# A change to a kernel

A Trainium2 kernel in Tile for eight cores. Each change is traced through the code before it is run; then its result is given, and at the end why.

## The inputs

From the reference program:

~~~python
D_MODEL = 2048
BATCH = 1
SEQ = 256
DEPTH = 2
N_A_LAYERS = DEPTH // 2
N_B_LAYERS = DEPTH - N_A_LAYERS
NSA_HEADS = 16
NSA_KV_HEADS = 4
NSA_GROUP = NSA_HEADS // NSA_KV_HEADS
NSA_HEAD_DIM = D_MODEL // NSA_HEADS
CMP_BLOCK = 32
CMP_STRIDE = 16
CMP_HIDDEN = 4 * NSA_HEAD_DIM
SEL_BLOCK = 64
SEL_TOPK = 16
WINDOW = 512
FORCE_SCORE = 1.0e4
NSA_IN_COLS = NSA_HEADS * NSA_HEAD_DIM + 6 * NSA_KV_HEADS * NSA_HEAD_DIM + 3 * NSA_HEADS
DIFF_HEADS = 16
DIFF_KV_HEADS = 4
DIFF_GROUP = DIFF_HEADS // DIFF_KV_HEADS
DIFF_HEAD_DIM = D_MODEL // (2 * DIFF_HEADS)
DIFF_KV_COLS = DIFF_KV_HEADS * 2 * DIFF_HEAD_DIM * 2
D_FF = 4 * D_MODEL
ROPE_THETA = 500000.0
ROPE_FRACTION = 4
Q_BLOCK = 128
NORM_EPS = 1e-6
kernel_name = "yoco_nsa_diffattn_hybrid"
_drawn_inputs = setup_float32
def setup_float32(seed: int = 0) -> dict:
    key = jax.random.key(0)
    ks = jax.random.split(key, 20)
    f32 = jnp.float32
    nrm = lambda k, shape, s: jax.random.normal(k, shape, f32) * s
    dk, d = NSA_HEAD_DIM, DIFF_HEAD_DIM
    return {
        "x": nrm(ks[0], (BATCH, SEQ, D_MODEL), 1.0),
        "attn_norm_g": 1.0 + nrm(ks[1], (DEPTH, D_MODEL), 0.02),
        "mlp_norm_g": 1.0 + nrm(ks[2], (DEPTH, D_MODEL), 0.02),
        "final_norm_g": 1.0 + nrm(ks[3], (D_MODEL,), 0.02),
        "nsa_w_in": nrm(ks[4], (N_A_LAYERS, D_MODEL, NSA_IN_COLS), D_MODEL ** -0.5),
        "nsa_cmp_pos": nrm(ks[5], (N_A_LAYERS, 2, CMP_BLOCK, dk), 0.1),
        "nsa_cmp_w1": nrm(ks[6], (N_A_LAYERS, 2, CMP_BLOCK * dk, CMP_HIDDEN), (CMP_BLOCK * dk) ** -0.5),
        "nsa_cmp_w2": nrm(ks[7], (N_A_LAYERS, 2, CMP_HIDDEN, dk), CMP_HIDDEN ** -0.5),
        "nsa_w_out": nrm(ks[8], (N_A_LAYERS, D_MODEL, D_MODEL), D_MODEL ** -0.5),
        "kv_norm_g": 1.0 + nrm(ks[9], (D_MODEL,), 0.02),
        "kv_w_shared": nrm(ks[10], (D_MODEL, DIFF_KV_COLS), D_MODEL ** -0.5),
        "diff_w_q": nrm(ks[11], (N_B_LAYERS, D_MODEL, 2 * DIFF_HEADS * d), D_MODEL ** -0.5),
        "diff_lambda": nrm(ks[12], (N_B_LAYERS, 4, d), 0.1),
        "diff_subln_g": 1.0 + nrm(ks[13], (N_B_LAYERS, 2 * d), 0.02),
        "diff_w_out": nrm(ks[14], (N_B_LAYERS, DIFF_HEADS * 2 * d, D_MODEL), D_MODEL ** -0.5),
        "mlp_w_up": nrm(ks[15], (DEPTH, D_MODEL, D_FF), D_MODEL ** -0.5),
        "mlp_w_down": nrm(ks[16], (DEPTH, D_FF, D_MODEL), D_FF ** -0.5),
    }
def setup_float32(seed=0):
    import zlib
    import numpy as np
    out = dict(_drawn_inputs(seed))
    spreads = {}
    factors = {'attn_norm_g': 6.256, 'final_norm_g': 2.935, 'kv_norm_g': 6.159, 'diff_subln_g': 7.152}
    for name, (base, spread) in spreads.items():
        noise = np.random.default_rng([zlib.crc32(name.encode()), seed]).standard_normal(out[name].shape)
        drawn = base * np.exp(spread * noise) if base else spread * noise
        out[name] = __import__('jax').numpy.asarray(drawn.astype(out[name].dtype))
    for name, factor in factors.items():
        out[name] = (out[name] * factor).astype(out[name].dtype)
    return out
def setup_inputs():
    return {k: jnp.asarray(v).astype(jnp.bfloat16) for k, v in setup_float32(0).items()}
~~~

## The kernel

This version passes the check below. Parts that the changes do not touch are left out, as marked.

~~~python
import math
from contextlib import ExitStack
import ml_dtypes
import numpy as np
import concourse.bass as bass
from concourse import mybir
BF = mybir.dt.bfloat16
F32 = mybir.dt.float32
FH = mybir.dt.float16
ALU = mybir.AluOpType
ACTF = mybir.ActivationFunctionType
AX = mybir.AxisListType
ENG = mybir.EngineType
S = 256
D = 2048
EPS = 1e-6
NEG = -1.0e30
LAMBDA_INIT = 0.8 - 0.6 * math.exp(-0.3 * 1)
GROUPS = [list(range(8))]
AG = "R p f -> S p R f"
def input_shard_spec():
    c8 = ("core_a", "core_b", "hbm")
# ... lines 23 to 37 left out
    half = rot // 2
# ... lines 39 to 52 left out
def kernel(tc, ins, outs):
    nc = tc.nc
    out = outs[0]
    V, A, G, PE = nc.vector, nc.scalar, nc.gpsimd, nc.tensor
    pid = nc.partition_id()
    hh = pid // 2
    jj = pid % 2
    ra, ca, sa = rope_consts(128, 1)
    rb, cb, sb = rope_consts(64, 2)
# ... lines 62 to 69 left out
    tab_d = nc.inline_tensor(tab.astype(np.float16), name="rope_tab")
    cm_d = nc.inline_tensor(cm.reshape(128, 64).astype(ml_dtypes.bfloat16), name="cmp_mask")
    with tc.sbuf_pool(name="main", bufs=1) as mp, \
# ... lines 73 to 77 left out
        K = 1024
        def mt(shape, name, off, dt=BF):
            return mp.tile(shape, dt, name=name, offset=off)
# ... lines 81 to 83 left out
        up1 = mt([128, 16, 1024], "up1", 32 * K)
        xt = mt([128, 2, 2048], "xt", 64 * K)
        xT = mt([128, 16, 256], "xT", 72 * K, FH)
        E = mt([128, 8, 3, 256], "E", 80 * K, FH)
# ... lines 88 to 93 left out
        def st_tile(name, n, shape=None):
            return sp.tile(shape or [128, n], F32, name=name)
        def sb(name, shape, dt=BF):
            return sp.tile(shape, dt, name=name)
        def rot(name, shape, dt, tag, bufs):
            return sp.tile(shape, dt, name=name, tag=tag, bufs=bufs)
        phase = ExitStack()
        ph = phase.enter_context(tc.sbuf_pool(name="attn1", bufs=1))
        def pb(name, shape, dt=BF, **kw):
            return ph.tile(shape, dt, name=name, **kw)
        chain = []
        SYNC = mybir.DependencyInfo(mybir.DependencyClass.Sync, mybir.DependencyReason.DATA)
        def load(dst, src, depth=3):
            d = nc.sync.dma_start(out=dst, in_=src)
            if gate_on[0] is not None:
                tc.add_manual_dep(d.ins, gate_on[0].ins.name, SYNC, reason="load after send")
                gate_on[0] = None
            if depth and len(chain) >= depth:
                tc.add_manual_dep(d.ins, chain[-depth].ins.name, SYNC, reason="load depth")
            chain.append(d)
            return d
        gate_on = [None]
        x = ins["x"][0]
        ga = pb("ga", [64, 128])
        nc.sync.dma_start(out=ga[0:32, :], in_=ins["attn_norm_g"].rearrange("l (k p) -> (l k) p", p=128))
        nc.sync.dma_start(out=ga[32:48, :], in_=ins["kv_norm_g"].rearrange("(k p) -> k p", p=128))
        for b in range(2):
            nc.sync.dma_start(out=xt[:, b, :], in_=x[b * 128:(b + 1) * 128, :])
        nc.sync.dma_start(out=ga[48:52, :], in_=ins["mlp_norm_g"].rearrange("l (j p) -> (l j) p", p=128))
        nc.sync.dma_start(out=ga[52:53, :], in_=ins["diff_subln_g"][:, :])
        A.preload_act_table_set("natural_log_exp_and_others")
        win = ins["nsa_w_in"][0]
        wkv_src = win[:, bass.ds(pid * 384 + 2048, 384)].rearrange("(k p) n -> p k n", p=128)
        for i in range(4):
            load(wkv[:, 4 * i:4 * i + 4, :], wkv_src[:, 4 * i:4 * i + 4, :], depth=0)
        wq_src = win[:, bass.ds(pid * 256, 256)].rearrange("(k p) n -> p k n", p=128)
        for i in range(4):
            load(wq[:, 4 * i:4 * i + 4, :], wq_src[:, 4 * i:4 * i + 4, :])
        tabs = sb("tabs", [128, 1280], FH)
        load(tabs[:], tab_d[:, :])
        pos = pb("pos", [8, 128])
        load(pos[:], ins["nsa_cmp_pos"][0, 0])
        def load_up(dst, layer, part=range(8)):
            src = ins["mlp_w_up"][layer].rearrange("(k p) n -> p k n", p=128)
            for i in part:
                kk = [(0, 4), (2, 6), (8, 12), (10, 14), (1, 5), (3, 7), (9, 13), (11, 15)][i]
                sl = slice(kk[0], kk[1] + 1, 4)
                load(dst[:, sl, :], src[:, sl, :])
        def load_dn(dst, layer):
            src = ins["mlp_w_down"][layer].rearrange("(r m p) n -> p r m n", m=8, p=128)
            dv = dst[:].rearrange("p (r m) n -> p r m n", m=8)
            for m in range(8):
                load(dv[:, :, m, :], src[:, :, m, :])
        ident = sb("ident", [128, 128], FH)
        identf = sb("identf", [128, 128], F32)
        onesf = sb("onesf", [128, 128], F32)
        onesb = sb("onesb", [128, 128])
        caus = sb("caus", [128, 128])
        epsc = sb("epsc", [128, 1], F32)
        wsrc = sb("wsrc", [128, 256])
        V.memset(wsrc[:], 0.0)
        V.memset(epsc[:], EPS)
# ... lines 156 to 158 left out
        G.affine_select(out=identf[:], in_=identf[:], compare_op=ALU.not_equal, fill=1.0, base=0,
                        pattern=[[-1, 128]], channel_multiplier=1)
        V.tensor_copy(ident[:], identf[:])
        identb = sb("identb", [128, 128])
        V.tensor_copy(identb[:], identf[:])
        G.memset(caus[:], 0.0)
        G.affine_select(out=caus[:], in_=caus[:], compare_op=ALU.is_ge, fill=NEG, base=0,
                        pattern=[[-1, 128]], channel_multiplier=1)
        RA, CA, SA = tabs[:, 0:128], tabs[:, 128:384], tabs[:, 384:640]
        RB, CB, SB = tabs[:, 640:768], tabs[:, 768:1024], tabs[:, 1024:1280]
        c4 = pb("c4", [128, 5, 240], FH)
        V.memset(c4[:], 0.0)
        def acc(name):
            return pa.tile([128, 512], F32, name=name, tag="acc")
        def tmp(name, shape=(128, 512), dt=F32):
            return pt.tile(list(shape), dt, name=name, tag="tmp")
        def mm(o, l, r, start, stop):
            return PE.matmul(o, l, r, start=start, stop=stop, skip_group_check=True)
        def warm(n):
            w_ = tmp("warm")
            for _ in range(n):
                mm(w_[:, 0:256], wsrc[:, 0:128], wsrc[:], True, True)
        warm(14)
        def rsqrt_ms(dst, ss, n):
            ln = wk.tile(list(dst.shape), F32, name="ln", tag=f"ln{dst.shape[-1]}")
            A.activation(ln[:], ss, ACTF.Ln, bias=epsc[:, 0:1], scale=1.0 / n)
            A.activation(dst, ln[:], ACTF.Exp, scale=-0.5)
        def row_bcast(name, col):
            dg = wk.tile([128, 2, 128], F32, name="dg", tag="dg")
            for b in range(2):
                V.tensor_scalar(dg[:, b, :], identf[:], col[:, b:b + 1], None, op0=ALU.mult)
            ps = tmp("rbc")
            for b in range(2):
                PE.matmul(ps[:, b * 128:(b + 1) * 128], onesf[:], dg[:, b, :], start=True, stop=True)
            r = rot(name, [128, 256], F32, "rsb", 2)
            V.tensor_copy(r[:], ps[:, 0:256])
            return r
        ss0 = st_tile("ss0", 2)
        rs0 = st_tile("rs0", 2)
        def square0(b):
            junk = mt([128, 2048], f"junk{b}", (120 + 4 * b) * K)
            A.activation(junk[:], xt[:, b, :], ACTF.Square, accum_out=ss0[:, b:b + 1])
        xps = [tmp(f"xps{kq}", (128, 4, 256), BF) for kq in range(4)]
        for b in range(2):
            if b == 1:
                gps = pa.tile([128, 64], BF, name="gps", tag="acc")
                PE.transpose(gps[:, 0:53], ga[0:53, :], identb[0:53, 0:53])
                gT = sb("gT", [128, 64], F32)
                V.tensor_copy(gT[:, 0:53], gps[:, 0:53])
                g_a0, g_a1, g_kv = gT[:, 0:16], gT[:, 16:32], gT[:, 32:48]
                subg = st_tile("subg", 1)
                V.tensor_scalar(subg[:], gT[:, 52:53], 1.0 - LAMBDA_INIT, None, op0=ALU.mult)
            for kq in range(4):
                for i in range(4):
                    k = kq * 4 + i
                    PE.transpose(xps[kq][:, i, b * 128:(b + 1) * 128], xt[:, b, k * 128:(k + 1) * 128], identb[:])
        square0(0)
        for i in range(4):
            A.activation(xT[:, 4 + i, :], xps[1][:, i, :], ACTF.Copy, scale=g_a0[:, 4 + i:5 + i])
        square0(1)
        for kq in (0, 2, 3):
            V.tensor_tensor(xT[:, kq * 4:kq * 4 + 4, :], xps[kq][:],
                            g_a0[:, kq * 4:kq * 4 + 4].unsqueeze(2).to_broadcast([128, 4, 256]), op=ALU.mult)
        rsqrt_ms(rs0[:], ss0[:], D)
        nrs0 = st_tile("nrs0", 2)
        kvp = [acc(f"kvp{s}") for s in range(3)]
        for k in range(12):
            for s in range(3):
                mm(kvp[s][:, 0:256], wkv[:, k, s * 128:(s + 1) * 128], xT[:, k, :], k == 0, False)
        rsb0 = row_bcast("rsb0", rs0)
        V.tensor_scalar(nrs0[:], rs0[:], -1.0, None, op0=ALU.mult)
        for s in range(3):
            for k in range(12, 16):
                mm(kvp[s][:, 0:256], wkv[:, k, s * 128:(s + 1) * 128], xT[:, k, :], False, k == 15)
        HP = pb("HP", [128, 8, 244], FH)
        STG = [st_tile(f"stg{i}", 0, [128, 8, 2]) for i in range(3)]
        def bcast(cc, sem, dst, src):
            cc.remote_dma_broadcast_einops(dst, src, remote_sem=sem, repeat=AG)
            cc.wait_inc(sem, 16, acquire=[dst])
        def rope(dst_list, src, rm, cmat, smat, ps_name):
            rp = tmp(ps_name)
            mm(rp[:, 0:256], rm, src, True, True)
            u = pb("ru", [128, 256], FH, tag="ru", bufs=2)
            v = pb("rv", [128, 256], FH, tag="rv", bufs=2)
            V.tensor_tensor(u[:], rp[:, 0:256], smat, op=ALU.mult)
            V.tensor_tensor(v[:], src, cmat, op=ALU.mult)
            for dst, lo, hi in dst_list:
                V.tensor_tensor(dst[lo:hi, :], u[lo:hi, :], v[lo:hi, :], op=ALU.add)
        def scores(unit, ql, kr, den):
            a, b = unit
            nk = 128 * (b + 1)
            ps = tmp(f"sc{a}{b}", (128, 2, 256))
            mm(ps[:, :, b * 128:(b + 1) * 128], identb[:], caus[:].unsqueeze(1).to_broadcast([128, 2, 128]), True, False)
            for i in range(2):
                mm(ps[:, i, 0:nk], ql[i][:, b * 128:(b + 1) * 128], kr[i][:, 0:nk], False, True)
            nm = pb("nm", [128, 2], F32, tag="nm", bufs=4)
            V.tensor_reduce(nm[:], ps[:, :, 0:nk], axis=AX.X, op=ALU.max, negate=True)
            p = pb("p", [128, 2, 256], FH, tag="p", bufs=4)
            for i in range(2):
                A.activation(p[:, i, 0:nk], ps[:, i, 0:nk], ACTF.Exp, bias=nm[:, i:i + 1], accum_out=den[:, b, i:i + 1])
            return p
        def recip(den, mul):
            rd = pb("rd", [128, 2, 2], F32, tag="rd", bufs=2)
            V.reciprocal(rd[:], den[:])
            V.tensor_tensor(rd[:], rd[:], mul, op=ALU.mult)
            return rd
        def diag(rd, b):
            dg = pb("dgm", [128, 2, 128], FH, tag="dgm", bufs=4)
            for i in range(2):
                V.tensor_scalar(dg[:, i, :], ident[:], rd[:, b, i:i + 1], None, op0=ALU.mult)
            return dg
        with tc.collective(replica_groups=GROUPS, sems=9, stream="a",
                           shared_outs=[E[:], HP[:], OG1[0][:], OG1[1][:], X1G[0][:], X1G[1][:], STG[0][:]]) as cc:
            for s in range(3):
                kvs = wk.tile([128, 256], FH, name="kvs", tag="kvs", bufs=3)
                V.tensor_tensor(kvs[:], kvp[s][:, 0:256], rsb0[:], op=ALU.mult)
                bcast(cc, cc.sems[s], E[:, :, s, :], kvs[:])
            gate_on[0] = cc.last_trigger
            w1_src = ins["nsa_cmp_w1"][0, 0].rearrange("(l p) n -> p l n", p=128)
            for i in range(2):
                load(w1[:, 4 * i:4 * i + 4, :], w1_src[:, 4 * i:4 * i + 4, :])
            wg = pb("wg", [128, 16, 6])
            load(wg[:], win[:, bass.ds(pid * 6 + 5120, 6)].rearrange("(k p) n -> p k n", p=128))
            xo = pb("xo", [128, 2, 256])
            load(xo[:], x[:, bass.ds(pid * 256, 256)].rearrange("(b p) n -> p b n", p=128))
            CM = pb("CM", [128, 64])
            load(CM[:], cm_d[:, :])
            w2 = pb("w2", [128, 2, 4, 128])
            load(w2[:], ins["nsa_cmp_w2"][0].rearrange("j (p c) d -> p j c d", c=4))
            Ev = E[:].rearrange("p r s f -> p (r s) f")
            E4 = Ev.rearrange("p (t h) f -> p t h f", h=4)
            q = pb("q", [128, 2, 256], FH)
            qr = pb("qr", [128, 2, 256], FH)
            qp = [acc("qp0"), tmp("qp1")]
            for k in range(16):
                for a in range(2):
                    mm(qp[a][:, 0:256], wq[:, k, a * 128:(a + 1) * 128], xT[:, k, :], k == 0, k == 15)
            for a in range(2):
                V.scalar_tensor_tensor(q[:, a, :], qp[a][:, 0:256], 128.0 ** -0.5, rsb0[:], op0=ALU.mult, op1=ALU.mult)
            pps = tmp("pps", (128, 8), BF)
            PE.transpose(pps[:], pos[:], identb[0:8, 0:8])
            A.copy(c4[:, 4, 0:8], pps[:])
            rp = tmp("rq")
            mm(rp[:], RA, q[:], True, True)
            ru = pb("ru", [128, 2, 256], FH, tag="ru", bufs=2)
            rv = pb("rv", [128, 2, 256], FH, tag="rv", bufs=2)
            two = [128, 2, 256]
            V.tensor_tensor(rv[:], q[:], CA.unsqueeze(1).to_broadcast(two), op=ALU.mult)
            V.tensor_tensor(ru[:], rp[:].rearrange("p (a b) -> p a b", a=2), SA.unsqueeze(1).to_broadcast(two), op=ALU.mult)
            V.tensor_tensor(qr[:], ru[:], rv[:], op=ALU.add)
            G.tensor_copy(c4[:, 0:4, 0:232], Ev[:, bass.ds(jj * 4, 4), bass.ds(hh * 8, 232)])
            krb = pb("krb", [128, 2, 256], FH)
            rp = tmp("rk")
            ksw = E4[:, 2:6:2, bass.ds(hh, 1), :].rearrange("p t o f -> p t (o f)")
            vsw = E4[:, 3:6:2, bass.ds(hh, 1), :].rearrange("p t o f -> p t (o f)")
            mm(rp[:], RA, ksw, True, True)
            vps = tmp("vps", (128, 2, 2, 128), FH)
            for i in range(2):
                for kb in range(2):
                    PE.transpose(vps[:, i, kb, :], vsw[:, i, kb * 128:(kb + 1) * 128], ident[:])
            vv = pb("vv", [128, 2, 2, 128], FH)
            ru = pb("ru", [128, 2, 256], FH, tag="ru", bufs=2)
            rv = pb("rv", [128, 2, 256], FH, tag="rv", bufs=2)
            V.tensor_tensor(rv[:], ksw, CA.unsqueeze(1).to_broadcast(two), op=ALU.mult)
            V.tensor_tensor(ru[:], rp[:].rearrange("p (a b) -> p a b", a=2), SA.unsqueeze(1).to_broadcast(two), op=ALU.mult)
            V.tensor_tensor(krb[:], ru[:], rv[:], op=ALU.add)
            A.copy(vv[:], vps[:])
            krl = [krb[:, i, :] for i in range(2)]
            units = [(0, 0), (0, 1), (1, 0), (1, 1)]
            dens = [pb(f"den{a}", [128, 2, 2], F32) for a in range(2)]
            ps_ = [scores(u, [qr[:, u[0], :]] * 2, krl, dens[u[0]]) for u in units]
            hps = tmp("hps", (128, 4, 80))
            for l in range(8):
                for c in range(4):
                    mm(hps[:, c, 0:75], w1[:, l, c::4], c4[:, :, l:l + 225:16], l == 0 and c == 0, l == 7)
            hp_ = pb("hp_", [128, 4, 61], FH)
            V.tensor_copy(hp_[:], hps[:, :, 0:61])
            bcast(cc, cc.sems[3], HP[:], hp_[:].rearrange("p c n -> p (c n)"))
            gate_on[0] = cc.last_trigger
            lamv = sb("lamv", [128, 4, 64])
            load(lamv[:], ins["diff_lambda"][0].rearrange("a b -> (a b)").unsqueeze(0).to_broadcast([128, 256]).rearrange("p (a b) -> p a b", a=4))
            gF = sb("gF", [128, 256])
            load(gF[:], ins["final_norm_g"][:].unsqueeze(0).to_broadcast([128, 256]))
            load(wo1[:], ins["nsa_w_out"][0].rearrange("(k p) n -> p k n", p=128))
            load_up(up1, 0, range(3))
            gp = tmp("gp", (128, 2, 8))
            for b in range(2):
                for k in range(16):
                    mm(gp[:, b, 0:6], xT[:, k, b * 128:(b + 1) * 128], wg[:, k, :], k == 0, k == 15)
            gate = st_tile("gate", 0, [128, 2, 6])
            for b in range(2):
                V.tensor_scalar(gate[:, b, :], gp[:, b, 0:6], nrs0[:, b:b + 1], 80.0, op0=ALU.mult, op1=ALU.min)
            A.activation(gate[:], gate[:], ACTF.Exp)
            V.tensor_scalar(gate[:], gate[:], 1.0, None, op0=ALU.add)
            V.reciprocal(gate[:], gate[:])
            gv = gate[:].rearrange("p b (a g) -> p a b g", g=3)
            x0 = rot("x0", [128, 2, 256], F32, "xn", 2)
            xps = pa.tile([128, 2, 256], BF, name="xops", tag="acc")
            for j in range(2):
                for b in range(2):
                    PE.transpose(xps[:, j, b * 128:(b + 1) * 128], xo[:, b, j * 128:(j + 1) * 128], identb[:])
            A.copy(x0[:], xps[:])
            x0g = rot("x0g", [128, 2, 256], F32, "xg", 1)
            for j in range(2):
                A.activation(x0g[:, j, :], x0[:, j, :], ACTF.Copy, scale=gT[:, 48 + j:49 + j])
            ops = [acc(f"ops{a}") for a in range(2)]
            def nsa_t(n, rd):
                a, b = units[n]
                p = ps_[n]
                dg = diag(rd, b)
                tp = tmp("tp", (128, 2, 2, 128))
                for i in range(2):
                    for kb in range(b + 1):
                        mm(tp[:, i, kb, :], p[:, i, kb * 128:(kb + 1) * 128], dg[:, i, :], True, True)
                pT = pb("pT", [128, 2, 2, 128], FH, tag="pT", bufs=2)
                (A.copy if n % 2 else V.tensor_copy)(pT[:, :, 0:b + 1, :], tp[:, :, 0:b + 1, :])
                return n, pT
            def nsa_pv(n, pT):
                a, b = units[n]
                for i in range(2):
                    for kb in range(b + 1):
                        mm(ops[a][:, b * 128:(b + 1) * 128], vv[:, i, kb, :], pT[:, i, kb, :],
                           b == 0 and i == 0 and kb == 0, False)
            rd = recip(dens[0], gv[:, 0, :, 1:3])
            t0 = nsa_t(0, rd)
            t1 = nsa_t(1, rd)
            nsa_pv(*t0)
            hid = acc("hid").rearrange("p (j c n) -> p j c n", j=2, c=16)[:, :, 0:4, 0:15]
            HPv = HP[:].rearrange("p r (c n) -> p r c n", c=4)
            for r in range(8):
                mm(hid[:, r % 2], ident[:], HPv[:, r, :, bass.ds(hh * 15, 15)], r == 0, False)
                mm(hid[:, r % 2], ident[:], HPv[:, r, :, 60:61].to_broadcast([128, 4, 15]), False, r >= 6)
            h2 = pb("h2", [128, 2, 4, 15], F32)
            hT = pb("hT", [128, 2, 4, 15], FH)
            A.activation(h2[:], hid, ACTF.Square)
            V.tensor_scalar(h2[:], h2[:], 0.044715, 1.0, op0=ALU.mult, op1=ALU.add)
            V.tensor_tensor(h2[:], h2[:], hid, op=ALU.mult)
            V.tensor_scalar(h2[:], h2[:], -27.0, None, op0=ALU.max)
            A.activation(h2[:], h2[:], ACTF.Exp, scale=-2.0 * math.sqrt(2.0 / math.pi))
            A.activation(h2[:], h2[:], ACTF.Ln, bias=onesf[:, 0:1])
            A.activation(h2[:], h2[:], ACTF.Exp, scale=-1.0)
            rd = recip(dens[1], gv[:, 1, :, 1:3])
            t2 = nsa_t(2, rd)
            nsa_pv(*t1)
            V.tensor_tensor(hT[:], h2[:], hid, op=ALU.mult)
            kvc = tmp("kvc")
            for c in range(4):
                mm(kvc[:, 0:15], w2[:, 0, c, :], hT[:, 0, c, :], c == 0, False)
            for c in range(4):
                mm(kvc[0:15, 128:256], hT[:, 1, c, :], w2[:, 1, c, :], False, c == 3)
            t3 = nsa_t(3, rd)
            kcT = pb("kcT", [128, 15], FH)
            V.tensor_copy(kcT[:], kvc[:, 0:15])
            vc = pb("vc", [16, 128], FH)
            A.copy(vc[0:15, :], kvc[0:15, 128:256])
            scp = acc("scp").rearrange("p (a b) -> p a b", b=16)[:, 0:4, :]
            mm(scp.rearrange("p a b -> p (a b)"), identb[:], CM[:], True, False)
            for u, (a, b) in enumerate(units):
                mm(scp[:, u, 0:15], q[:, a, b * 128:(b + 1) * 128], kcT[:], False, True)
            nsa_pv(*t2)
            nsa_pv(*t3)
            mc = st_tile("mc", 4)
            sc = pb("scs", [128, 4, 16], F32)
            Pc = pb("Pc", [128, 4, 16], FH)
            V.tensor_reduce(mc[:], scp, axis=AX.X, op=ALU.max)
            V.tensor_tensor(sc[:], scp, mc[:].unsqueeze(2).to_broadcast([128, 4, 16]), op=ALU.subtract)
            A.activation(sc[:], sc[:], ACTF.Exp)
            V.tensor_reduce(mc[:], sc[:], axis=AX.X, op=ALU.add)
            V.reciprocal(mc[:], mc[:])
            V.tensor_tensor(mc[:].rearrange("p (a b) -> p a b", a=2), mc[:].rearrange("p (a b) -> p a b", a=2),
                            gv[:, :, :, 0], op=ALU.mult)
            V.tensor_tensor(Pc[:], sc[:], mc[:].unsqueeze(2).to_broadcast([128, 4, 16]), op=ALU.mult)
            pcp = tmp("pcp", (16, 4, 128), FH)
            for u in range(4):
                PE.transpose(pcp[:, u, :], Pc[:, u, :], ident[:])
            pcT = pb("pcT", [16, 4, 128], FH)
            V.tensor_copy(pcT[:, 0:2, :], pcp[:, 0:2, :])
            A.copy(pcT[:, 2:4, :], pcp[:, 2:4, :])
            for a in range(2):
                for b in range(2):
                    mm(ops[a][:, b * 128:(b + 1) * 128], vc[0:15, :], pcT[0:15, a * 2 + b, :], False, True)
                os_ = pb("os", [128, 256], FH, tag="os", bufs=2)
                V.tensor_copy(os_[:], ops[a][:, 0:256])
                bcast(cc, cc.sems[4 + a], OG1[a][:], os_[:])
            gate_on[0] = cc.last_trigger
            load_up(up1, 0, range(3, 8))
            warm(12)
            def out_proj(wo, og, xprev, xg, sends, gcol, xname):
                ps = [acc(f"op_{xname}{j}") for j in range(2)]
                for R in range(8):
                    for j in range(2):
                        mm(ps[j][:, 0:256], wo[:, 2 * R, j * 128:(j + 1) * 128], og[0][:, R, :], R == 0, False)
                for j in range(2):
                    for R in range(8):
                        mm(ps[j][:, 0:256], wo[:, 2 * R + 1, j * 128:(j + 1) * 128], og[1][:, R, :], False, R == 7)
                return emit_res(ps, xprev, xg, sends, gcol, xname)
            def emit_res(ps, xprev, xg, sends, gcol, xname):
                xn = rot(xname, [128, 2, 256], F32, "xn", 2)
                for j in range(2):
                    s_ = wk.tile([128, 256], BF, name="xs", tag="xs")
                    if gcol is None:
                        V.tensor_tensor(s_[:], ps[j][:, 0:256], xprev[:, j, :], op=ALU.add)
                    else:
                        V.scalar_tensor_tensor(s_[:], ps[j][:, 0:256], gcol[:, j:j + 1], xg[:, j, :], op0=ALU.mult, op1=ALU.add)
                    sends[j](s_)
                    V.tensor_tensor(xn[:, j, :], ps[j][:, 0:256], xprev[:, j, :], op=ALU.add)
                return xn
            def emit_stats(xn, send):
                sp_ = tmp("stp", (128, 8))
                for j in range(2):
                    sq = wk.tile([128, 256], BF, name="sq", tag="sq")
                    A.activation(sq[:], xn[:, j, :], ACTF.Square)
                    for b in range(2):
                        mm(sp_[:, b:b + 1], sq[:, b * 128:(b + 1) * 128], onesb[:, 0:1], j == 0 and b == 0, j == 1)
                s_ = wk.tile([128, 2], F32, name="sts", tag="sts")
                A.copy(s_[:], sp_[:, 0:2])
                send(s_)
            def rs_from(stg, name):
                tot = wk.tile([128, 2], F32, name="tot", tag="tot")
                V.tensor_reduce(tot[:], stg[:].rearrange("p r b -> p b r"), axis=AX.X, op=ALU.add)
                rs = st_tile(name, 2)
                rsqrt_ms(rs[:], tot[:], D)
                return rs
            x1 = out_proj(wo1, OG1, x0, x0g,
                          [lambda s_, j=j: bcast(cc, cc.sems[6 + j], X1G[j][:], s_[:]) for j in range(2)],
                          gT[:, 48:50], "x1")
            emit_stats(x1, lambda s_: bcast(cc, cc.sems[8], STG[0][:], s_[:]))
            gate_on[0] = cc.last_trigger
        dn1 = mt([128, 64, 256], "dn1", 64 * K)
        load_dn(dn1, 0)
        def mlp_up(layer, up, xg, stg, cc, H):
            ps = [acc(f"up{layer}_{i}") for i in range(4)]
            def reg(m):
                return ps[m % 4][:, (m // 4) * 256:(m // 4) * 256 + 256]
            warm(10)
            for m in range(8):
                for R in range(8):
                    mm(reg(m), up[:, 2 * R, m * 128:(m + 1) * 128], xg[0][:, R, :], m < 4 and R == 0, False)
            rs = rs_from(stg, f"rsm{layer}")
            rb_ = None
            for m in range(8):
                for R in range(8):
                    mm(reg(m), up[:, 2 * R + 1, m * 128:(m + 1) * 128], xg[1][:, R, :], False, R == 7)
                if rb_ is None:
                    rb_ = row_bcast(f"rsmb{layer}", rs)
                w_ = wk.tile([128, 256], F32, name="w_", tag="w_")
                V.scalar_tensor_tensor(w_[:], reg(m), 0.0, rb_[:], op0=ALU.max, op1=ALU.mult)
                h_ = wk.tile([128, 256], BF, name="h_", tag="h_", bufs=3)
                A.activation(h_[:], w_[:], ACTF.Square)
                bcast(cc, cc.sems[m], H[:, m, :, :], h_[:])
        phase.close()
        ph = phase.enter_context(tc.sbuf_pool(name="mlp1", bufs=1))
        H1 = ph.tile([128, 8, 8, 256], BF, name="H1")
        with tc.collective(replica_groups=GROUPS, sems=8, stream="b", shared_outs=[H1[:]]) as cb_:
            mlp_up(0, up1, X1G, STG[0], cb_, H1)
            gate_on[0] = cb_.last_trigger
        load(kvw[:], ins["kv_w_shared"].rearrange("(k p) n -> p k n", p=128))
        for i in range(2):
            load(q2w[:, 8 * i:8 * i + 8, :], ins["diff_w_q"][0].rearrange("(k p) n -> p k n", p=128)[:, 8 * i:8 * i + 8, :])
        up2 = mt([128, 16, 1024], "up2", 0)
        load_up(up2, 1)
        def fold_norms():
            for j in range(2):
                for k in range(j, 16, 2):
                    V.tensor_scalar(kvwh[:, k, :], kvw[:, k, :], g_kv[:, k:k + 1], None, op0=ALU.mult)
                for k in range(j, 16, 2):
                    if k % 4 < 2:
                        V.tensor_scalar(q2wh[:, k, :], q2w[:, k, :], g_a1[:, k:k + 1], None, op0=ALU.mult)
                    else:
                        A.activation(q2wh[:, k, :], q2w[:, k, :], ACTF.Copy, scale=g_a1[:, k:k + 1])
        kvwh, q2wh = kvw[:].bitcast(FH), q2w[:].bitcast(FH)
        lp = sb("lp", [128, 2, 64], F32)
        lvv = lamv[:].rearrange("p (a b) f -> p a b f", b=2)
        V.tensor_tensor(lp[:], lvv[:, :, 0, :], lvv[:, :, 1, :], op=ALU.mult)
        ls = st_tile("ls", 2)
        V.tensor_reduce(ls[:], lp[:], axis=AX.X, op=ALU.add)
        A.activation(ls[:], ls[:], ACTF.Exp)
        lmul = st_tile("lmul", 2)
        V.memset(lmul[:, 0:1], 1.0)
        V.tensor_scalar(lmul[:, 1:2], ls[:, 1:2], ls[:, 0:1], -LAMBDA_INIT, op0=ALU.subtract, op1=ALU.add)
        KV2 = sb("KV2", [128, 8, 256], FH)
        OG2 = [mt([128, 8, 256], f"og2_{a}", (104 + 4 * a) * K) for a in range(2)]
        X3G = [mt([128, 8, 256], f"x3g_{j}", (112 + 4 * j) * K) for j in range(2)]
        with tc.collective(replica_groups=GROUPS, sems=9, stream="a",
                           shared_outs=[X2G[0][:], X2G[1][:], STG[1][:], KV2[:], OG2[0][:], OG2[1][:],
                                        X3G[0][:], X3G[1][:], STG[2][:]]) as cc:
            x2 = rot("x2", [128, 2, 256], F32, "xn", 2)
            for j in range(2):
# ... lines 547 to 551 left out
                s_ = wk.tile([128, 256], FH, name="xh", tag="xh")
# ... lines 553 to 574 left out
            for j in range(2):
                for R in range(8):
                    mm(kp[:, 0:256], kvwh[:, 2 * R + j, :], X2G[j][:, R, :], j == 0 and R == 0, j == 1 and R == 7)
                if j == 1:
                    rs2 = rs_from(STG[1], "rs2")
                    rsb2 = row_bcast("rsb2", rs2)
                    kvs = wk.tile([128, 256], FH, name="kvs", tag="kvs", bufs=3)
# ... lines 582 to 605 left out
            lmb = lmul[:].unsqueeze(1).to_broadcast([128, 2, 2])
            def diff_t(n, rd):
                a, b = units[n]
                p = ps_[n]
                dg = diag(rd, b)
                tp = tmp("tp2", (128, 2, 128))
                for kb in range(b + 1):
                    for i in range(2):
                        mm(tp[:, kb, :], p[:, i, kb * 128:(kb + 1) * 128], dg[:, i, :], i == 0, i == 1)
                pT = pb("pT2", [128, 2, 128], FH, tag="pT2", bufs=2)
                (A.copy if n % 2 else V.tensor_copy)(pT[:, 0:b + 1, :], tp[:, 0:b + 1, :])
                return n, pT
            def diff_pv(n, pT):
                a, b = units[n]
                for kb in range(b + 1):
                    mm(ops[a][:, b * 128:(b + 1) * 128], v2[:, kb, :], pT[:, kb, :], b == 0 and kb == 0, kb == b)
            def subln(a):
                sq = pb("osq", [128, 256], BF, tag="osq", bufs=2)
                A.activation(sq[:], ops[a][:, 0:256], ACTF.Square)
                sps = tmp("sps")
                mm(sps[:, 0:256], onesb[:], sq[:], True, True)
                rst = pb("rst", [128, 256], F32, tag="rst", bufs=2)
                rsqrt_ms(rst[:], sps[:, 0:256], 128)
                os_ = pb("os", [128, 256], BF, tag="os", bufs=2)
                V.scalar_tensor_tensor(os_[:], ops[a][:, 0:256], subg[:, 0:1], rst[:], op0=ALU.mult, op1=ALU.mult)
                bcast(cc, cc.sems[4 + a], OG2[a][:], os_[:])
# ... lines 632 to 656 left out
        H2 = ph.tile([128, 8, 8, 256], BF, name="H2")
        with tc.collective(replica_groups=GROUPS, sems=8, stream="b", shared_outs=[H2[:]]) as cb_:
            mlp_up(1, up2, X3G, STG[2], cb_, H2)
        FG = [mt([128, 8, 256], f"fg_{b}", (120 + 4 * b) * K) for b in range(2)]
        STF = [st_tile(f"stf{b}", 0, [128, 8, 1]) for b in range(2)]
        with tc.collective(replica_groups=GROUPS, sems=4, stream="a",
                           shared_outs=[FG[0][:], FG[1][:], STF[0][:], STF[1][:]]) as cc:
            for b in range(2):
# ... lines 665 to 669 left out
                x4 = wk.tile([128, 256], F32, name="x4", tag="x4")
                V.tensor_tensor(x4[:], ps[:, 0:256], x3t[:, b, :], op=ALU.add)
                sf = wk.tile([128, 1], F32, name="sf", tag="sf")
                jk = wk.tile([128, 256], BF, name="jk", tag="jk")
                A.activation(jk[:], x4[:], ACTF.Square, accum_out=sf[:])
                s_ = wk.tile([128, 256], BF, name="xs", tag="xs")
# ... lines 676 to 678 left out
        for b in range(2):
            tot = wk.tile([128, 1], F32, name="ftot", tag="ftot")
            V.tensor_reduce(tot[:], STF[b][:].rearrange("p r o -> p (r o)"), axis=AX.X, op=ALU.add)
            rf = wk.tile([128, 1], F32, name="rf", tag="rf")
# ... lines 683 to 688 left out
~~~

## The check

Each version is built for the chip and then run in the instruction-level simulator with its race detector on. The run must end, and the outputs must be finite and agree with the reference within bounds. A version can fail by a data race, a semaphore race, a deadlock, NaN or inf, wrong values, a read of memory that it has not written, or a refusal by the build. The simulator fills memory that was never written with NaN and refuses most reads of bytes that still belong to an earlier tile. Tile gives a tile its slot at its first write; tiles of one tag take their slots in the order in which the code first writes them, while other ready work may be reordered; a deadlock over slots is found when the kernel is built.

## Change 1, to the kernel above

~~~diff
--- before.py
+++ after.py
@@ -129,8 +129,10 @@
         wq_src = win[:, bass.ds(pid * 256, 256)].rearrange("(k p) n -> p k n", p=128)
         for i in range(4):
             load(wq[:, 4 * i:4 * i + 4, :], wq_src[:, 4 * i:4 * i + 4, :])
+        wg = pb("wg", [128, 16, 6])
+        load(wg[:], win[:, bass.ds(pid * 6 + 5120, 6)].rearrange("(k p) n -> p k n", p=128))
         tabs = sb("tabs", [128, 1280], FH)
-        load(tabs[:], tab_d[:, :])
+        load(tabs[:, 0:640], tab_d[:, 0:640])
         pos = pb("pos", [8, 128])
         load(pos[:], ins["nsa_cmp_pos"][0, 0])
         def load_up(dst, layer, part=range(8)):
@@ -238,8 +240,8 @@
         def rope(dst_list, src, rm, cmat, smat, ps_name):
             rp = tmp(ps_name)
             mm(rp[:, 0:256], rm, src, True, True)
-            u = pb("ru", [128, 256], FH, tag="ru", bufs=2)
-            v = pb("rv", [128, 256], FH, tag="rv", bufs=2)
+            u = pb("ru1", [128, 256], FH, tag="ru1", bufs=2)
+            v = pb("rv1", [128, 256], FH, tag="rv1", bufs=2)
             V.tensor_tensor(u[:], rp[:, 0:256], smat, op=ALU.mult)
             V.tensor_tensor(v[:], src, cmat, op=ALU.mult)
             for dst, lo, hi in dst_list:
@@ -259,8 +261,7 @@
             return p
         def recip(den, mul):
             rd = pb("rd", [128, 2, 2], F32, tag="rd", bufs=2)
-            V.reciprocal(rd[:], den[:])
-            V.tensor_tensor(rd[:], rd[:], mul, op=ALU.mult)
+            G.tensor_tensor(rd[:], mul, den[:], op=ALU.divide)
             return rd
         def diag(rd, b):
             dg = pb("dgm", [128, 2, 128], FH, tag="dgm", bufs=4)
@@ -269,44 +270,44 @@
             return dg
         with tc.collective(replica_groups=GROUPS, sems=9, stream="a",
                            shared_outs=[E[:], HP[:], OG1[0][:], OG1[1][:], X1G[0][:], X1G[1][:], STG[0][:]]) as cc:
+            trig = []
             for s in range(3):
                 kvs = wk.tile([128, 256], FH, name="kvs", tag="kvs", bufs=3)
                 V.tensor_tensor(kvs[:], kvp[s][:, 0:256], rsb0[:], op=ALU.mult)
                 bcast(cc, cc.sems[s], E[:, :, s, :], kvs[:])
-            gate_on[0] = cc.last_trigger
+                trig.append(cc.last_trigger)
+            gate_on[0] = trig[1]
             w1_src = ins["nsa_cmp_w1"][0, 0].rearrange("(l p) n -> p l n", p=128)
             for i in range(2):
                 load(w1[:, 4 * i:4 * i + 4, :], w1_src[:, 4 * i:4 * i + 4, :])
-            wg = pb("wg", [128, 16, 6])
-            load(wg[:], win[:, bass.ds(pid * 6 + 5120, 6)].rearrange("(k p) n -> p k n", p=128))
             xo = pb("xo", [128, 2, 256])
             load(xo[:], x[:, bass.ds(pid * 256, 256)].rearrange("(b p) n -> p b n", p=128))
             CM = pb("CM", [128, 64])
             load(CM[:], cm_d[:, :])
             w2 = pb("w2", [128, 2, 4, 128])
             load(w2[:], ins["nsa_cmp_w2"][0].rearrange("j (p c) d -> p j c d", c=4))
+            load(tabs[:, 640:1280], tab_d[:, 640:1280])
+            lamv = sb("lamv", [128, 4, 64])
+            load(lamv[:], ins["diff_lambda"][0].rearrange("a b -> (a b)").unsqueeze(0).to_broadcast([128, 256]).rearrange("p (a b) -> p a b", a=4))
+            gF = sb("gF", [128, 256])
+            load(gF[:], ins["final_norm_g"][:].unsqueeze(0).to_broadcast([128, 256]))
             Ev = E[:].rearrange("p r s f -> p (r s) f")
             E4 = Ev.rearrange("p (t h) f -> p t h f", h=4)
             q = pb("q", [128, 2, 256], FH)
             qr = pb("qr", [128, 2, 256], FH)
             qp = [acc("qp0"), tmp("qp1")]
-            for k in range(16):
-                for a in range(2):
+            for a in range(2):
+                for k in range(16):
                     mm(qp[a][:, 0:256], wq[:, k, a * 128:(a + 1) * 128], xT[:, k, :], k == 0, k == 15)
-            for a in range(2):
                 V.scalar_tensor_tensor(q[:, a, :], qp[a][:, 0:256], 128.0 ** -0.5, rsb0[:], op0=ALU.mult, op1=ALU.mult)
-            pps = tmp("pps", (128, 8), BF)
-            PE.transpose(pps[:], pos[:], identb[0:8, 0:8])
-            A.copy(c4[:, 4, 0:8], pps[:])
-            rp = tmp("rq")
-            mm(rp[:], RA, q[:], True, True)
-            ru = pb("ru", [128, 2, 256], FH, tag="ru", bufs=2)
-            rv = pb("rv", [128, 2, 256], FH, tag="rv", bufs=2)
+                if a == 1:
+                    rope([(qr[:, 0, :], 0, 128)], q[:, 0, :], RA, CA, SA, "rq0")
+                    pps = tmp("pps", (128, 8), BF)
+                    PE.transpose(pps[:], pos[:], identb[0:8, 0:8])
+                    A.copy(c4[:, 4, 0:8], pps[:])
+            rope([(qr[:, 1, :], 0, 128)], q[:, 1, :], RA, CA, SA, "rq1")
             two = [128, 2, 256]
-            V.tensor_tensor(rv[:], q[:], CA.unsqueeze(1).to_broadcast(two), op=ALU.mult)
-            V.tensor_tensor(ru[:], rp[:].rearrange("p (a b) -> p a b", a=2), SA.unsqueeze(1).to_broadcast(two), op=ALU.mult)
-            V.tensor_tensor(qr[:], ru[:], rv[:], op=ALU.add)
-            G.tensor_copy(c4[:, 0:4, 0:232], Ev[:, bass.ds(jj * 4, 4), bass.ds(hh * 8, 232)])
+            A.copy(c4[:, 0:4, 0:232], Ev[:, bass.ds(jj * 4, 4), bass.ds(hh * 8, 232)])
             krb = pb("krb", [128, 2, 256], FH)
             rp = tmp("rk")
             ksw = E4[:, 2:6:2, bass.ds(hh, 1), :].rearrange("p t o f -> p t (o f)")
@@ -319,7 +320,7 @@
             vv = pb("vv", [128, 2, 2, 128], FH)
             ru = pb("ru", [128, 2, 256], FH, tag="ru", bufs=2)
             rv = pb("rv", [128, 2, 256], FH, tag="rv", bufs=2)
-            V.tensor_tensor(rv[:], ksw, CA.unsqueeze(1).to_broadcast(two), op=ALU.mult)
+            G.tensor_tensor(rv[:], ksw, CA.unsqueeze(1).to_broadcast(two), op=ALU.mult)
             V.tensor_tensor(ru[:], rp[:].rearrange("p (a b) -> p a b", a=2), SA.unsqueeze(1).to_broadcast(two), op=ALU.mult)
             V.tensor_tensor(krb[:], ru[:], rv[:], op=ALU.add)
             A.copy(vv[:], vps[:])
@@ -335,12 +336,8 @@
             V.tensor_copy(hp_[:], hps[:, :, 0:61])
             bcast(cc, cc.sems[3], HP[:], hp_[:].rearrange("p c n -> p (c n)"))
             gate_on[0] = cc.last_trigger
-            lamv = sb("lamv", [128, 4, 64])
-            load(lamv[:], ins["diff_lambda"][0].rearrange("a b -> (a b)").unsqueeze(0).to_broadcast([128, 256]).rearrange("p (a b) -> p a b", a=4))
-            gF = sb("gF", [128, 256])
-            load(gF[:], ins["final_norm_g"][:].unsqueeze(0).to_broadcast([128, 256]))
             load(wo1[:], ins["nsa_w_out"][0].rearrange("(k p) n -> p k n", p=128))
-            load_up(up1, 0, range(3))
+            load_up(up1, 0, range(4))
             gp = tmp("gp", (128, 2, 8))
             for b in range(2):
                 for k in range(16):
@@ -383,30 +380,31 @@
             t0 = nsa_t(0, rd)
             t1 = nsa_t(1, rd)
             nsa_pv(*t0)
-            hid = acc("hid").rearrange("p (j c n) -> p j c n", j=2, c=16)[:, :, 0:4, 0:15]
+            rd = recip(dens[1], gv[:, 1, :, 1:3])
+            t2 = nsa_t(2, rd)
+            nsa_pv(*t1)
+            hid = acc("hid")[:, 0:120].rearrange("p (j c n) -> p j c n", j=2, c=4)
             HPv = HP[:].rearrange("p r (c n) -> p r c n", c=4)
             for r in range(8):
                 mm(hid[:, r % 2], ident[:], HPv[:, r, :, bass.ds(hh * 15, 15)], r == 0, False)
                 mm(hid[:, r % 2], ident[:], HPv[:, r, :, 60:61].to_broadcast([128, 4, 15]), False, r >= 6)
+            t3 = nsa_t(3, rd)
+            nsa_pv(*t2)
             h2 = pb("h2", [128, 2, 4, 15], F32)
             hT = pb("hT", [128, 2, 4, 15], FH)
             A.activation(h2[:], hid, ACTF.Square)
-            V.tensor_scalar(h2[:], h2[:], 0.044715, 1.0, op0=ALU.mult, op1=ALU.add)
-            V.tensor_tensor(h2[:], h2[:], hid, op=ALU.mult)
-            V.tensor_scalar(h2[:], h2[:], -27.0, None, op0=ALU.max)
-            A.activation(h2[:], h2[:], ACTF.Exp, scale=-2.0 * math.sqrt(2.0 / math.pi))
+            V.scalar_tensor_tensor(h2[:], h2[:], 1.0 / 0.044715, hid, op0=ALU.add, op1=ALU.mult)
+            V.tensor_scalar(h2[:], h2[:], -27.0 / 0.044715, None, op0=ALU.max)
+            A.activation(h2[:], h2[:], ACTF.Exp, scale=-2.0 * math.sqrt(2.0 / math.pi) * 0.044715)
             A.activation(h2[:], h2[:], ACTF.Ln, bias=onesf[:, 0:1])
             A.activation(h2[:], h2[:], ACTF.Exp, scale=-1.0)
-            rd = recip(dens[1], gv[:, 1, :, 1:3])
-            t2 = nsa_t(2, rd)
-            nsa_pv(*t1)
             V.tensor_tensor(hT[:], h2[:], hid, op=ALU.mult)
+            nsa_pv(*t3)
             kvc = tmp("kvc")
             for c in range(4):
                 mm(kvc[:, 0:15], w2[:, 0, c, :], hT[:, 0, c, :], c == 0, False)
             for c in range(4):
                 mm(kvc[0:15, 128:256], hT[:, 1, c, :], w2[:, 1, c, :], False, c == 3)
-            t3 = nsa_t(3, rd)
             kcT = pb("kcT", [128, 15], FH)
             V.tensor_copy(kcT[:], kvc[:, 0:15])
             vc = pb("vc", [16, 128], FH)
@@ -415,8 +413,6 @@
             mm(scp.rearrange("p a b -> p (a b)"), identb[:], CM[:], True, False)
             for u, (a, b) in enumerate(units):
                 mm(scp[:, u, 0:15], q[:, a, b * 128:(b + 1) * 128], kcT[:], False, True)
-            nsa_pv(*t2)
-            nsa_pv(*t3)
             mc = st_tile("mc", 4)
             sc = pb("scs", [128, 4, 16], F32)
             Pc = pb("Pc", [128, 4, 16], FH)
@@ -424,24 +420,24 @@
             V.tensor_tensor(sc[:], scp, mc[:].unsqueeze(2).to_broadcast([128, 4, 16]), op=ALU.subtract)
             A.activation(sc[:], sc[:], ACTF.Exp)
             V.tensor_reduce(mc[:], sc[:], axis=AX.X, op=ALU.add)
-            V.reciprocal(mc[:], mc[:])
-            V.tensor_tensor(mc[:].rearrange("p (a b) -> p a b", a=2), mc[:].rearrange("p (a b) -> p a b", a=2),
-                            gv[:, :, :, 0], op=ALU.mult)
+            G.tensor_tensor(mc[:].rearrange("p (a b) -> p a b", a=2), gv[:, :, :, 0],
+                            mc[:].rearrange("p (a b) -> p a b", a=2), op=ALU.divide)
             V.tensor_tensor(Pc[:], sc[:], mc[:].unsqueeze(2).to_broadcast([128, 4, 16]), op=ALU.mult)
             pcp = tmp("pcp", (16, 4, 128), FH)
             for u in range(4):
                 PE.transpose(pcp[:, u, :], Pc[:, u, :], ident[:])
-            pcT = pb("pcT", [16, 4, 128], FH)
-            V.tensor_copy(pcT[:, 0:2, :], pcp[:, 0:2, :])
-            A.copy(pcT[:, 2:4, :], pcp[:, 2:4, :])
+            pcT = [pb(f"pcT{a}", [16, 2, 128], FH) for a in range(2)]
+            V.tensor_copy(pcT[0][:], pcp[:, 0:2, :])
+            A.copy(pcT[1][:], pcp[:, 2:4, :])
             for a in range(2):
                 for b in range(2):
-                    mm(ops[a][:, b * 128:(b + 1) * 128], vc[0:15, :], pcT[0:15, a * 2 + b, :], False, True)
+                    mm(ops[a][:, b * 128:(b + 1) * 128], vc[0:15, :], pcT[a][0:15, b, :], False, True)
                 os_ = pb("os", [128, 256], FH, tag="os", bufs=2)
                 V.tensor_copy(os_[:], ops[a][:, 0:256])
                 bcast(cc, cc.sems[4 + a], OG1[a][:], os_[:])
-            gate_on[0] = cc.last_trigger
-            load_up(up1, 0, range(3, 8))
+                if a == 0:
+                    gate_on[0] = cc.last_trigger
+            load_up(up1, 0, range(4, 8))
             warm(12)
             def out_proj(wo, og, xprev, xg, sends, gcol, xname):
                 ps = [acc(f"op_{xname}{j}") for j in range(2)]
@@ -482,8 +478,8 @@
             x1 = out_proj(wo1, OG1, x0, x0g,
                           [lambda s_, j=j: bcast(cc, cc.sems[6 + j], X1G[j][:], s_[:]) for j in range(2)],
                           gT[:, 48:50], "x1")
+            gate_on[0] = cc.last_trigger
             emit_stats(x1, lambda s_: bcast(cc, cc.sems[8], STG[0][:], s_[:]))
-            gate_on[0] = cc.last_trigger
         dn1 = mt([128, 64, 256], "dn1", 64 * K)
         load_dn(dn1, 0)
         def mlp_up(layer, up, xg, stg, cc, H):
@@ -491,14 +487,16 @@
             def reg(m):
                 return ps[m % 4][:, (m // 4) * 256:(m // 4) * 256 + 256]
             warm(10)
-            for m in range(8):
+            def half(m, j):
                 for R in range(8):
-                    mm(reg(m), up[:, 2 * R, m * 128:(m + 1) * 128], xg[0][:, R, :], m < 4 and R == 0, False)
+                    mm(reg(m), up[:, 2 * R + j, m * 128:(m + 1) * 128], xg[j][:, R, :],
+                       j == 0 and m < 4 and R == 0, j == 1 and R == 7)
+            for m in range(3):
+                half(m, 0)
             rs = rs_from(stg, f"rsm{layer}")
             rb_ = None
             for m in range(8):
-                for R in range(8):
-                    mm(reg(m), up[:, 2 * R + 1, m * 128:(m + 1) * 128], xg[1][:, R, :], False, R == 7)
+                half(m, 1)
                 if rb_ is None:
                     rb_ = row_bcast(f"rsmb{layer}", rs)
                 w_ = wk.tile([128, 256], F32, name="w_", tag="w_")
@@ -506,6 +504,8 @@
                 h_ = wk.tile([128, 256], BF, name="h_", tag="h_", bufs=3)
                 A.activation(h_[:], w_[:], ACTF.Square)
                 bcast(cc, cc.sems[m], H[:, m, :, :], h_[:])
+                if m + 3 < 8:
+                    half(m + 3, 0)
         phase.close()
         ph = phase.enter_context(tc.sbuf_pool(name="mlp1", bufs=1))
         H1 = ph.tile([128, 8, 8, 256], BF, name="H1")
~~~

### Trace

1. Hunks in the diff's order.
- `wg` and its load move ahead of `tabs`; the `tabs` load is split at column 640.
- `rope` uses tags `ru1`/`rv1`.
- `recip` becomes one GpSimd divide.
- The first gate becomes `trig[1]`; the `lamv`, `gF` and second-half `tabs` loads come earlier.
- The `q` loops become a-outer, with two `rope` calls writing `qr`. The `c4` copy goes from G to A, and one rotary product from V to G.
- `load_up` splits 4/4 instead of 3/5.
- The NSA units, `hid` and the GELU are reordered; `hid` is packed into 120 columns.
- `mc` uses a G divide; `pcT` becomes two tiles.
- Two gates move one send earlier.
- `mlp_up` is skewed by three row blocks.

2. Loads. Is any table byte read unwritten? `RA, CA, SA` cover columns 0:640, written by `load(tabs[:, 0:640], ...)`. `RB, CB, SB` cover 640:1280, written by the later load into the same tile, still before the second attention half in code order. `wg` is created once, in `attn1`, ahead of its reader `gp`. `lamv` and `gF` keep their names and their readers come later. Closed by the two complementary slices.

3. Gates. Could a load now overwrite something still in use? The gate in `load` adds a dependency on a trigger, so the gate moves are earlier starts. `dn1` at 64K to 96K covers `xt`, `xT` and `E` (80K to 92K). Their local readers are tracked by tile release, and remote writes into `E` were acquired by `cc.wait_inc(sem, 16, acquire=[dst])` before those reads. Dropping the wait on the STG trigger removes none of that. Could a cycle form? Each gate names a send already emitted: `trig[1]`, the a=0 output, the second X1 send. None of those sends needs the load it gates. Closed.

4. Space in `attn1`. `ru1` and `rv1` add 2 x 512 x 2 = 2048 bytes there; the old `ru`, `rv` tags stay because `krb` uses them. The two `pcT` tiles are 512 bytes each, equal to the old 1024. The visible tiles sum to about 32.8 KiB with padding against the 32 KiB `H1` that later takes the same stage. The pool declarations and part of `main` are left out, so an exact total cannot be formed. The printed `main` offsets reach 128 KiB; the printed small and work tiles add some 35 KiB. Against the roughly 208 KiB usable that the Trainium skill's SBUF page gives, several KiB remain, as far as the printed lines show.

5. Query path. For a=0: sixteen matmuls into `qp0`, start at k=0, stop at k=15, then `q[:, 0, :]` is written. For a=1: `qp1` the same, then `rope` reads `q[:, 0, :]`. Its destination `qr[:, 0, :]` is two-dimensional, so `dst[0:128, :]` is legal. After the loop `rope` writes `qr[:, 1, :]`. Both halves exist before `scores`. Temporary banks follow as qp1, rq0, pps, rq1, rk; each is freed by its V or A reader, and none waits for a later tile. Closed.

6. Engine moves. Does GpSimd touch PSUM? `rd`, `mul` (a view of `gate` or of `lmul`), `den`, `mc`, `ksw`, `CA` and `rv` are all SBUF. The G product is fp16 to fp16, and V keeps the product that reads PSUM `rp`. The skill does not list divide among GpSimd's operators; fp32 operands of equal shape [128,2,2] raise no printed objection, though this remains a risk. Operand order: `mul / den` equals the old reciprocal product, and `gv / mc` likewise. `den` is a sum of exponentials with the maximum subtracted, so it is positive. The in-place `mc` divide reads each element at its own address.
 G to G staleness across cores cannot arise: no G instruction reads another partition's result.
 `A.copy(c4...)` reads rows jj*4 to jj*4+3 of 24 and columns up to 24+232=256, inside `E`. Tile orders it after the V memset of `c4` and before the matmuls.

7. NSA order. The sequence is t0, t1, pv0, t2, pv1, hid, t3, pv2, pv3. `pT` has two slots: t2's write needs pv0, already emitted; t3's needs pv1, also emitted. No slot cycle. Accumulators first written run ops0, hid, ops1, scp. If there are four slots, as the four `up` tiles require at least, `scp` as the fourth after `xops` takes the bank freed by `A.copy(x0[:], xps[:])`. In ops[0], pv0 starts the bank; pv1 writes columns 128:256 with clear bits and overwrites; `vc` later adds. ops[1] behaves the same with pv2, pv3.

8. `hid`. 120 = 2*4*15. r=0 starts and clears the bank; r=0's second matmul adds. r=1 writes columns 60:120, bits clear, overwriting; r=2 to 7 add. All 120 columns are written before the Square. The GELU: (x² + 1/0.044715)·x is the old value divided by 0.044715; the clamp is divided likewise and the Exp scale multiplied back. The maximum exponent stays 27·1.596, about 43, finite in fp32. The `scalar_tensor_tensor` has one PSUM input, as the Trainium skill's PSUM page requires.

9. `pcT`. `pcp[:, 0:2, :]` holds u=0,1, that is a=0; `pcT[1]` holds u=2,3. The old index a*2+b matches `pcT[a][.., b, :]`. Sixteen partitions are written, fifteen read.

10. `mlp_up`. Is a group cleared while open? Before the loop, half(0..2, 0) start banks 0..2. Trip m=0: half(0,1) finishes, region 0 is evacuated, half(3,0) starts bank 3. Trip m=1: half(1,1), then half(4,0) into bank 0 columns 256:512 without start. By the skill's PSUM page those bits are clear since m=0's `first_mm`, so R=0 overwrites and R=1..7 add. m=4: half(4,1), then half(7,0) into bank 3's upper half. m=5..7 add no first halves. First halves: 0,1,2 plus 3..7, eight in all, each before its second half. Starts occur only for m<4, never after data in the bank's other half. V reading region 0 while PE writes region 4 shares a bank, but Tile orders same-bank accesses of two engines within one tensor. Bank 3 gets its slot later, with no other `acc` request between. Closed.

11. Weighing. No fault was followed to failure. The riskiest access is half(m+3, 0) into a bank whose other half is just being read, closed by the start condition `j == 0 and m < 4 and R == 0` and same-bank ordering. What remains is the GpSimd divide's legality and the unseen space total. The forecast is that it passes.

Verdict before the run: it passes the check (chance of passing: 82 in 100).

### Result

The version was refused by the build.

~~~text
AssertionError: tensor_tensor on nc.gpsimd: divide with in0 dt.float32, in1 dt.float32 and out dt.float32 has no Pool-engine datapath: with a floating-point out the Pool engine runs only pow, or add, subtract and mult on floating-point inputs (neuron-cc: NCC_IBIR766 "the Pool engine only supports pow/add/subtract/mult for float TensorTensor", or NCC_IXCG966 / NCC_IXCG083 when in0 is a 32- or 64-bit integer); use nc.vector.tensor_tensor
~~~

## Why change 1 failed

Another version passed the same check. Against the failing version:

~~~diff
--- before.py
+++ after.py
@@ -261,7 +261,8 @@
             return p
         def recip(den, mul):
             rd = pb("rd", [128, 2, 2], F32, tag="rd", bufs=2)
-            G.tensor_tensor(rd[:], mul, den[:], op=ALU.divide)
+            V.reciprocal(rd[:], den[:])
+            V.tensor_tensor(rd[:], rd[:], mul, op=ALU.mult)
             return rd
         def diag(rd, b):
             dg = pb("dgm", [128, 2, 128], FH, tag="dgm", bufs=4)
@@ -420,8 +421,9 @@
             V.tensor_tensor(sc[:], scp, mc[:].unsqueeze(2).to_broadcast([128, 4, 16]), op=ALU.subtract)
             A.activation(sc[:], sc[:], ACTF.Exp)
             V.tensor_reduce(mc[:], sc[:], axis=AX.X, op=ALU.add)
-            G.tensor_tensor(mc[:].rearrange("p (a b) -> p a b", a=2), gv[:, :, :, 0],
-                            mc[:].rearrange("p (a b) -> p a b", a=2), op=ALU.divide)
+            V.reciprocal(mc[:], mc[:])
+            V.tensor_tensor(mc[:].rearrange("p (a b) -> p a b", a=2), gv[:, :, :, 0],
+                            mc[:].rearrange("p (a b) -> p a b", a=2), op=ALU.mult)
             V.tensor_tensor(Pc[:], sc[:], mc[:].unsqueeze(2).to_broadcast([128, 4, 16]), op=ALU.mult)
             pcp = tmp("pcp", (16, 4, 128), FH)
             for u in range(4):
~~~

Change 1 moves two divisions to GpSimd. In `recip`, `G.tensor_tensor(rd[:], mul, den[:], op=ALU.divide)` replaces a Vector reciprocal and a multiply. In the softmax over `scp`, `G.tensor_tensor(` on `mc` divides `gv[:, :, :, 0]` by the row sum.

All operands are fp32: `rd` and the `den` tiles are created with `F32`, and `gate` (viewed as `gv`) and `mc` come from `st_tile`, which uses `F32`. That is the `in0 dt.float32, in1 dt.float32 and out dt.float32` of the message.

The rule comes from the message. With a floating-point out, Pool runs only `pow`, or `add`, `subtract` and `mult` on floating-point inputs. `divide` is in neither group, so the builder asserts while it traces the call.

Both sites fit the dtypes printed. The one met is likely `recip`, since `rd = recip(dens[0], gv[:, 0, :, 1:3])` is called before the `mc` lines.

The repair changes both sites: `V.reciprocal(rd[:], den[:])` with a Vector `mult`, and `V.reciprocal(mc[:], mc[:])` with a Vector `mult`. It cures the fault, because no Pool divide remains and the quotient is the same up to rounding. The other new Pool operation, `G.tensor_tensor(rv[:], ksw, ...)`, is a `mult` and stands in the passing version.

On a chip. The build refuses this version, so no program exists and nothing reaches a chip.

The trace in hindsight. Step 6 went wrong. It reached the deciding line, said that the skill does not list divide among GpSimd's operators, and then let "fp32 operands of equal shape [128,2,2] raise no printed objection" stand as the reason to go on. Absence of a rule carried the step, with only "though this remains a risk" beside it, although the operator itself was what had changed engine. Step 11 named the legality again only as a remainder.

The code showed the warning before the run: the kernel above keeps both divisions on Vector as `V.reciprocal` and a `mult`, and no printed line used `G.tensor_tensor` at all. The exact list of Pool operators is not printed there; it comes from the message.

Two smaller statements are also false, though neither bears on the failure. Step 1 says that the second-half `tabs` load comes earlier; it comes later, since the whole table was loaded before `pos` and columns 640:1280 now follow `w2`. Step 4's total is miscounted, as shown below. The counts for `hid` (120 columns), `mlp_up` (eight first halves, starts only for m below 4) and the `tabs` split recount correctly. Step 4's "about 32.8 KiB" should be about 32.1 KiB: with each tile rounded up to 32 bytes per partition, the printed `attn1` tiles come to 32,864 bytes. The passing version has the same tiles. The passing version also keeps every reordering that steps 3, 5 and 7 to 10 closed.

To carry over. When an elementwise operation is moved to GpSimd, check its operator against what Pool runs for that output dtype, as well as whether its operands avoid PSUM. Per this message, a float `tensor_tensor` there may be `pow`, `add`, `subtract` or `mult`, and `divide` is refused.
